# A change to a kernel

A Trainium2 kernel in Tile. Each change is traced through the code before it is run; then its result is given, and at the end why.

## The inputs

From the reference program:

~~~python
D_MODEL = 1024
BATCH = 1
SEQ = 512
DEPTH = 2
HEAD_DIM = 64
N_HEADS = D_MODEL // HEAD_DIM
BRANCH_WIDTH = N_HEADS * HEAD_DIM
N_MIXERS = 2
DILATED_PAIRS = ((128, 1), (512, 4), (2048, 16))
N_DIL_GROUPS = len(DILATED_PAIRS)
T5_BUCKETS = 32
T5_MAX_DISTANCE = 1024
GRID_W = 64
NA_ROWS = 8
NA_COLS = 16
NA_COL_BLOCK = 16
NA_SLAB = NA_COL_BLOCK + NA_COLS
RMS_EPS = 1e-6
NEG_INF = -1e30
N_A_LAYERS = (DEPTH + N_MIXERS - 1) // N_MIXERS
N_B_LAYERS = DEPTH // N_MIXERS
A_IN_COLS = N_DIL_GROUPS * 3 * BRANCH_WIDTH + BRANCH_WIDTH
B_IN_COLS = 4 * BRANCH_WIDTH
DEPTH_2 = 1
RWKV_HEADS = 8
RWKV_HEAD_DIM = 64
RWKV_WIDTH = RWKV_HEADS * RWKV_HEAD_DIM
DECAY_LORA = 64
ICLR_LORA = 64
GN_EPS = 64e-5
ATT_HEADS = 8
ATT_HEAD_DIM = 64
ATT_WIDTH = ATT_HEADS * ATT_HEAD_DIM
KV_LATENT = 128
IDX_HEADS = 8
IDX_HEAD_DIM = 64
TOPK_MAX = 256
Q_BLOCK = 128
NUM_BUCKETS = 32
MAX_DISTANCE = 128
NORM_EPS = 1e-6
N_SHIFT = 3 * RWKV_WIDTH + DECAY_LORA + ICLR_LORA
def setup_inputs(seed=0):
    out = dict(first_inputs(seed))
    for name, value in second_inputs(seed + 1).items():
        if name != "x":
            out[name + "_2"] = value
    return out
def setup_inputs(seed=0):
    import zlib
    import numpy as np
    out = dict(_drawn_inputs(seed))
    spreads = {}
    factors = {'norm_gain': 8.0,
     'a_q_gain': 8.0,
     'a_k_gain': 8.0,
     't5_bias': 8.0,
     'b_q_gain': 8.0,
     'b_k_gain': 8.0,
     'b_rpb': 7.016,
     'ada_b_2': 5.012,
     'norm_g_2': 4.584,
     'w2_2': 7.31,
     'a0_2': 2.811,
     'k_k_2': 49.984,
     'k_a_2': 4.95,
     'lnx_g_2': 64.0,
     'lnx_b_2': 200.0,
     'kv_norm_g_2': 24.944,
     'w_uk_2': 3.067,
     'rel_bias_2': 42.914,
     'w0_2': 3.783}
    for name, (base, spread) in spreads.items():
        noise = np.random.default_rng([zlib.crc32(name.encode()), seed]).standard_normal(out[name].shape)
        drawn = base * np.exp(spread * noise) if base else spread * noise
        out[name] = __import__('jax').numpy.asarray(drawn.astype(out[name].dtype))
    for name, factor in factors.items():
        out[name] = (out[name] * factor).astype(out[name].dtype)
    return out
~~~

## The kernel

This version passes the check below. Parts that the changes do not touch are left out, as marked.

~~~python
import math
from contextlib import ExitStack
import numpy as np
import concourse.bass as bass
import concourse.tile as tile
from concourse import mybir
F32 = mybir.dt.float32
F32R = mybir.dt.float32r
AF = mybir.ActivationFunctionType
ALU = mybir.AluOpType
AX = mybir.AxisListType
PSUM = bass.MemoryType.PSUM
DRAM = bass.MemoryType.DRAM
P = 128
S = 512
D = 1024
NT = S // P
KC = D // P
H = 16
DH = 64
EPS = 1e-6
GN_EPS = 64e-5
KAPPA = math.exp(-0.5)
BIG = 1.0e30
# ... lines 25 to 32 stand in the diff
    for k in dims:
        off += ap[k][0] * (ap[k][1] - 1)
        ap[k][0] = -ap[k][0]
    return bass.AP(tensor=v.tensor, offset=off, ap=ap)
def pv_cols():
    cols, n = {}, 0
    for name, w in (("ng0", 8), ("ng1", 8), ("ng2", 8), ("gqa", 3), ("gka", 3), ("gqb", 1), ("gkb", 1),
                    ("c", 8), ("adb_shift", 8), ("adb_scale", 8), ("mu_m", 1), ("mu_k", 4), ("mu_r", 4), ("mu_v", 4),
                    ("w0", 4), ("a0", 4), ("kk", 4), ("ka", 4), ("rk", 4), ("lng", 4), ("lnb", 4), ("kvg", 1)):
# ... lines 42 to 45 left out
class Build:
    def __init__(self, ctx, tc, a):
# ... lines 48 to 52 left out
        self.wp = pool("wp", 2)
        self.work = None
        self.small = pool("small", 4)
        self.ps = pool("ps", 1, PSUM)
        self.dram = pool("dram", 1, DRAM)
    def psum(self, tag, bufs, name):
        return self.ps.tile([P, 512], F32, tag=tag, bufs=bufs, name=name)
    def wk(self, tag, bufs, name, shape=(P, 512), dt=F32):
        return self.work.tile(list(shape), dt, tag=tag, bufs=bufs, name=name)
# ... lines 62 to 82 left out
    def rstd(self, ss, n, scale, name, which=0):
        nc = self.nc
        r = self.small.tile([P, n], F32, tag=f"rs{n}", name=f"rs_{name}")
        nc.scalar.activation(r, ss, AF.Ln, scale=scale, bias=self.eps[:, which:which + 1])
        nc.scalar.activation(r, r, AF.Exp, scale=-0.5)
        ms = self.small.tile([P, n], F32, tag=f"ms{n}", name=f"ms_{name}")
        nc.vector.tensor_scalar(ms, ss, scale, (EPS, GN_EPS)[which], op0=ALU.mult, op1=ALU.add)
# ... lines 90 to 94 left out
    def wload(self, src, name, width=512):
        nc = self.nc
        parts = []
        for h in range(KC // 2):
            raw = self.wp.tile([P, 2, 512], F32, tag="raw", bufs=3, name=f"raw_{name}_{h}")
            r = raw[:, :, :width]
            nc.sync.dma_start(r, src[:, 2 * h:2 * h + 2, :])
            hi = self.wp.tile([P, 2, 512], F32R, tag="hi", bufs=5, name=f"hi_{name}_{h}")
            lo = self.wp.tile([P, 2, 512], F32R, tag="lo", bufs=5, name=f"lo_{name}_{h}")
            nc.scalar.activation(hi[:, :, :width], r, AF.Copy)
            nc.vector.tensor_tensor(lo[:, :, :width], r, hi[:, :, :width], op=ALU.subtract)
            parts += [(hi[:, 0], lo[:, 0]), (hi[:, 1], lo[:, 1])]
        return parts
# ... lines 108 to 123 left out
    def norm_split(self, x, gain, name, place, tags=(("qk", 15), ("sq", 2), (P, 512))):
        nc = self.nc
        self.h1 = self.keep.tile([P, KC, PAD + S], F32R, tag="h1", name=f"h1_{name}")
        self.h2 = self.keep.tile([P, KC, PAD + S], F32R, tag="h2", name=f"h2_{name}")
# ... lines 128 to 163 left out
        ps = self.psum("tr", 3, "psF0")
# ... lines 165 to 168 left out
        ps = self.psum("tr", 3, "psF12")
# ... lines 170 to 192 left out
    def headnorm(self, ps, nh, name):
        nc = self.nc
        sq = self.wk("sq", 2, f"sq_{name}")
# ... lines 196 to 204 left out
    def act_tok(self, off, step=1):
# ... lines 206 to 209 left out
    def a_quad_proj(self, n):
        nc, a = self.nc, self.a
        q = {}
        for g in range(3):
# ... lines 214 to 217 left out
            for i in range(NT):
# ... lines 219 to 224 left out
                for pr in range(2):
# ... lines 226 to 229 left out
                    src = tr[:, 256 + P * pr:256 + P * pr + P]
                    if g == 0:
                        nc.scalar.activation(kt[pr][:, PAD + P * i:PAD + P * i + P], src, AF.Copy)
                        if i == 0:
                            nc.scalar.activation(kt[pr][:, PAD + S:], src[:, :PAD], AF.Copy)
                        if i == NT - 1:
                            nc.scalar.activation(kt[pr][:, :PAD], src[:, PAD:], AF.Copy)
                    else:
                        nc.scalar.activation(
                            kt[pr][:, :S].rearrange("p (r m) -> p r m", r=4)[:, :, 32 * i:32 * i + 32],
                            src.rearrange("p (m r) -> p r m", r=4), AF.Copy)
            q["q", g], q["k", g] = qt, kt
        w = self.wload(a["wA"][5 * n + 3], f"A{n}v")
        for r in range(4):
# ... lines 244 to 246 left out
            nc.scalar.activation(v, ps, AF.Copy)
            q["v12", r] = v
        w = self.wload(a["wA"][5 * n + 4], f"A{n}g")
        for j in range(2):
            v = self.wk("v", 9, f"V0_{n}{j}")
            for jj in range(2):
                ps = self.psum("pj", 2, f"pjAv0{n}{j}{jj}")
                self.proj(ps[:, :256], w, self.act_tok(P * (2 * j + jj)), 0, 256)
                nc.scalar.activation(v[:, 256 * jj:256 * jj + 256], ps[:, :256], AF.Copy)
            q["v0", j] = v
        for pr in range(2):
            ps = self.psum("pj", 2, f"pjAg{n}{pr}")
            self.projT(ps, w, self.mov_tok, 256 + P * pr)
            q["g", pr] = self.silu(ps, f"A{n}{pr}")
        return q
# ... lines 262 to 270 stand in the diff
        nc = self.nc
        L = self.wk("L", 3, f"L_{name}")
        mx = self.small.tile([P, 1], F32, tag="mx", name=f"mx_{name}")
        l2 = L[:, :n]
# ... lines 275 to 278 left out
        nc.vector.tensor_tensor_reduce(l2, p2, tab, 1.0, 3.0e38, ALU.add, ALU.min, mx)
        return L, mx
    def a_quad_attn(self, n, q):
# ... lines 282 to 286 left out
        for hh in range(4):
# ... lines 288 to 290 left out
            for i in range(NT):
                nm = f"A{h}_{i}"
                s = self.psum("s", 2, f"s_{nm}")
                qs = lambda g, c0, c1: q["q", g][pr][b:b + DH, P * i + c0:P * i + c1]
                nc.tensor.matmul(s[:, 0:256], qs(0, 0, P), q["k", 0][pr][b:b + DH, P * i:P * i + 256],
                                 start=True, stop=True)
                for g in (1, 2):
                    for r in range(4):
                        nc.tensor.matmul(s[32 * r:32 * r + 32, 255 + g::2], qs(g, 32 * r, 32 * r + 32),
                                         q["k", g][pr][b:b + DH, P * (3 - r):P * (3 - r) + P], start=True, stop=True,
                                         tile_position=(b, 32 * r))
# ... lines 302 to 304 left out
                L, mx = self.softmax_tail(s, tv, 512, nm)
# ... lines 306 to 309 left out
                for blk in range(4):
                    src = L[:, P * blk:P * blk + P] if blk < 2 else L[:, 254 + blk::2]
# ... lines 312 to 322 left out
                for g in (1, 2):
                    for r in range(4):
                        c = 256 * (g - 1) + DH * hh
                        nc.tensor.matmul(ov[32 * r:32 * r + 32], pT[:, 128 * (g + 1) + 32 * r:128 * (g + 1) + 32 * r + 32],
                                         q["v12", 3 - r][:, c:c + DH], start=False, stop=g == 2,
                                         tile_position=(0, 32 * r))
# ... lines 329 to 343 left out
    def split_act(self, yT, name, nk=KC):
        nc = self.nc
        h1 = self.keep.tile([P, KC, PAD + S], F32R, tag="h1", name=f"h1_{name}")
        h2 = self.keep.tile([P, KC, PAD + S], F32R, tag="h2", name=f"h2_{name}")
# ... lines 348 to 350 left out
        self.h1, self.h2 = h1, h2
# ... lines 352 to 442 left out
    def b_quad_attn(self, n, q):
        nc = self.nc
        rsum, outs = {}, {}
        for hh in range(4):
# ... lines 447 to 449 left out
            for t in range(4):
# ... lines 451 to 457 left out
                L, mx = self.softmax_tail(s, tab[:, 256 * v:256 * v + 256], 256, nm)
# ... lines 459 to 510 left out
                raw = self.wp.tile([P, 2, 512], F32, tag="raw", bufs=3, name=f"rawada_{name}{m}{h}")
# ... lines 512 to 521 left out
    def modulation(self):
# ... lines 523 to 526 left out
        nc.scalar.activation(ca, c, AF.Exp, scale=-1.0)
        nc.vector.tensor_scalar(ca, ca, 1.0, None, op0=ALU.add)
        nc.vector.reciprocal(ca, ca)
        nc.vector.tensor_tensor(ca, ca, c, op=ALU.mult)
        self.cact = ca
        ones = self.const.tile([P, P], F32, name="ones")
        nc.gpsimd.memset(ones, 1.0)
        self.ones = ones
        accs = self.ada(range(4), "qk", 15, "m")
        ps = self.psum("tr", 3, "psada")
        for m in range(16):
            nc.tensor.matmul(ps[:, m:m + 1], accs[m // 4][:, P * (m % 4):P * (m % 4) + P], ones[:, 0:1],
# ... lines 539 to 541 left out
        nc.vector.tensor_tensor(md[:, 0:8], ps[:, 0:8], self.pv[:, s0:s0 + 8], op=ALU.add)
        nc.vector.tensor_tensor(md[:, 8:16], ps[:, 8:16], self.pv[:, b0:b0 + 8], op=ALU.add)
        g0 = PV["ng2"][0]
        nc.vector.scalar_tensor_tensor(md[:, 8:16], md[:, 8:16], 1.0, self.pv[:, g0:g0 + 8], op0=ALU.add, op1=ALU.mult)
        self.mod = md
    def shift_mix(self, ps, mu, out, name):
        nc = self.nc
        p = self.wk("tmp", NTMP, f"p_{name}", (P, 520))
        nc.gpsimd.memset(p[:, 0:1], 0.0)
        nc.scalar.activation(p[:, 1:S + 1], ps, AF.Copy)
        d = self.wk("tmp", NTMP, f"d_{name}", (P, 520))
        nc.gpsimd.tensor_tensor(d[:, :S], p[:, :S], p[:, 1:S + 1], op=ALU.subtract)
        nc.vector.scalar_tensor_tensor(out, d[:, :S], mu, p[:, 1:S + 1], op0=ALU.mult, op1=ALU.add)
    def tmp(self, name):
# ... lines 556 to 567 stand in the diff
        ps = self.psum("pj", 2, f"pj_{name}")
        self.projT(ps, w, self.mov_tok, P * j)
# ... lines 570 to 582 stand in the diff
        self.nw0 = self.wk("nw0", 1, "nw0", (P, 16))
        c = PV["w0"][0]
        nc.vector.tensor_scalar(self.nw0[:, 0:4], self.pv[:, c:c + 4], -1.0, None, op0=ALU.mult)
        c = PV["a0"][0]
        nc.vector.tensor_scalar(self.nw0[:, 4:8], self.pv[:, c:c + 4], -1.0, None, op0=ALU.mult)
        c = PV["ka"][0]
        nc.vector.tensor_scalar(self.nw0[:, 8:12], self.pv[:, c:c + 4], -1.0, 1.0, op0=ALU.mult, op1=ALU.add)
    def rwkv_prep(self):
        nc, a = self.nc, self.a
        self.rwkv_consts()
        w = self.wload(a["wmisc"], "misc", 384)
        ps = self.feature_proj(w, 0, "wad")
# ... lines 595 to 597 left out
        nc.scalar.activation(th, th, AF.Exp, scale=2.0)
        nc.gpsimd.tensor_scalar(th, th, 1.0, None, op0=ALU.add)
        nc.vector.reciprocal(th, th)
        nc.vector.tensor_scalar(th, th, -2.0, 1.0, op0=ALU.mult, op1=ALU.add)
        ps = self.feature_proj(w, 1, "kiw")
        kiw = self.tmp("kiw")[:, :S]
        nc.scalar.activation(kiw[:64], ps[:64], AF.Copy)
        nc.scalar.activation(flip(kiw[64:].rearrange("p (i q) -> p i q", q=P), 2),
                             ps[64:].rearrange("p (i q) -> p i q", q=P), AF.Copy)
        self.kiT = self.wk("kiT", 1, "kiT")
        nc.sync.dma_start(self.kiT[:64], kiw[:64])
        nc.sync.dma_start(self.kiT[64:], kiw[:64])
        self.wi = self.wk("wi", 1, "wi", (P, NT * 8))
        tr = self.psum("tr", 3, "tr_wi")
        for i in range(NT):
# ... lines 613 to 615 left out
        ps = self.feature_proj(w, 2, "ckv")
        ckv = self.tmp("ckv")[:, :S]
        nc.scalar.activation(ckv, ps, AF.Copy)
        sq = self.tmp("ckvsq")[:, :S]
        nc.scalar.activation(sq, ps, AF.Square)
        pss = self.psum("tr", 3, "ss_ckv")
        nc.tensor.matmul(pss, self.ones, sq, start=True, stop=True)
        r = self.tmp("ckvr")[:, :S]
        self.rsqrt_wide(r, pss, 1.0 / P, EPS, "ckv")
# ... lines 625 to 629 left out
        wr_ = self.wload(a["wr2"], "r2")
        self.rkr = []
        for j in range(4):
            ps = self.feature_proj(wr_, j, f"r{j}")
            r = self.wk("rkr", 4, f"rkr{j}")
            self.shift_mix(ps, self.pvc("mu_r", j), r, f"r{j}")
            self.rkr.append(r)
        wk_ = self.wload(a["wk2"], "k2")
        for j in range(4):
# ... lines 639 to 645 stand in the diff
            for c in range(8):
                nc.vector.tensor_tensor_scan(cs3[:, c, 1:], self.onesrow[:, :64], sg[:, 64 * c:64 * c + 64], 0.0,
                                             ALU.mult, ALU.add)
            Di = self.tmp(f"Di{j}")[:, :S].rearrange("p (c t) -> p c t", t=64)
            nc.scalar.activation(Di, cs3[:, :, 1:], AF.Exp, scale=KAPPA)
            nc.scalar.activation(cs, cs, AF.Exp, scale=-KAPPA)
            Dd = cs3
            nc.vector.tensor_copy(self.Dc[:, 8 * j:8 * j + 8], Dd[:, :, 64])
# ... lines 654 to 660 stand in the diff
            kk = self.tmp(f"kk{j}")[:, :S]
            nc.vector.tensor_scalar(kk, k, self.pvc("kk", j), None, op0=ALU.mult)
# ... lines 663 to 669 stand in the diff
            nc.vector.scalar_tensor_tensor(self.ART[:, j, :, 0:64], c3(kk), -1.0, Dd[:, :, 0:64],
                                           op0=ALU.mult, op1=ALU.mult)
            bk = [self.wk("bk", 8, f"BKT{j}{x}", (P, 4, P)) for x in range(2)]
            nc.gpsimd.tensor_tensor(kk, kk, av, op=ALU.mult)
            nc.vector.tensor_scalar(av, av, self.pvc("ka", j), self.nw0[:, 8 + j:9 + j], op0=ALU.mult, op1=ALU.add)
            nc.vector.tensor_tensor(k, k, av, op=ALU.mult)
            for x in range(2):
                for o in range(2):
                    ce = slice(4 * x + o, 4 * x + 4, 2)
                    ko = 64 * o
                    nc.vector.tensor_tensor(bk[x][:, o::2, ko:ko + 64], c3(k)[:, ce], Di[:, ce], op=ALU.mult)
                    nc.vector.tensor_tensor(bk[x][:, o::2, 64 - ko:128 - ko], c3(kk)[:, ce], Di[:, ce], op=ALU.mult)
                for c in range(4):
                    self.BKT[j, 4 * x + c] = bk[x][:, c, :]
# ... lines 684 to 686 left out
        wv_ = self.wload(a["wv2"], "v2")
        self.vT = []
        for f in range(4):
            ps = self.feature_proj(wv_, f, f"v{f}")
            v = self.wk("vT", 4, f"vT{f}")
            self.shift_mix(ps, self.pvc("mu_v", f), v, f"v{f}")
            self.vT.append(v)
    def rsqrt_wide(self, r, pss, scale, eps, name):
        nc = self.nc
        ms = self.tmp(f"ms_{name}")[:, :S]
        nc.vector.tensor_scalar(ms, pss, scale, eps, op0=ALU.mult, op1=ALU.add)
        nc.scalar.activation(r, ms, AF.Ln)
        nc.scalar.activation(r, r, AF.Exp, scale=-0.5)
        self.newton(r, ms, name)
    def newton(self, r, ms, name):
        nc = self.nc
        t = self.tmp(f"nt_{name}")[:, :S]
        nc.gpsimd.tensor_tensor(t, r, r, op=ALU.mult)
        nc.vector.scalar_tensor_tensor(t, t, -0.5, ms, op0=ALU.mult, op1=ALU.mult)
        nc.vector.scalar_tensor_tensor(r, t, 1.5, r, op0=ALU.add, op1=ALU.mult)
    def rsqrt_clamped(self, r, pss, name):
        nc = self.nc
        ms = self.tmp(f"ms_{name}")[:, :S]
        nc.vector.tensor_scalar(ms, pss, 1e-24, None, op0=ALU.max)
# ... lines 711 to 716 stand in the diff
        units = [(c, j) for c in (2 * b, 2 * b + 1) for j in range(4)]
        tv = self.psum("tr", 3, f"trv{b}")
        for f in range(4):
            nc.tensor.transpose(tv[:, P * f:P * f + P], self.vT[f][:, P * b:P * b + P], self.ident)
        for c in (2 * b, 2 * b + 1):
            ko = 64 * (c % 2)
            gr = self.ctile(f"gr{c}", (P, 8, 64))
            lk = self.ctile(f"lk{c}", (P, 8, 64))
            for h2 in range(2):
                p0 = H2[h2]
                ps = self.psum("s", 2, f"gram{c}{h2}")
                for j in range(4):
                    nc.tensor.matmul(ps[:, P * j:P * j + P], self.BKT[j, c][p0:p0 + 64], self.ART[p0:p0 + 64, j, c, :],
                                     start=True, stop=True)
                g4 = ps.rearrange("p (u t) -> p u t", t=P)
                nc.vector.tensor_tensor(gr[:, h2::2, :], g4[:, :, 64:],
                                        self.incl[:, None, :].to_broadcast([P, 4, 64]), op=ALU.mult)
                nc.vector.tensor_tensor(lk[ko:ko + 64, h2::2, :], g4[ko:ko + 64, :, :64],
                                        self.strict[ko:ko + 64, None, :].to_broadcast([64, 4, 64]), op=ALU.mult)
            tr = self.psum("tr", 3, f"trbk{c}")
            for j in range(4):
                nc.tensor.transpose(tr[:, P * j:P * j + P], self.BKT[j, c], self.ident)
            bt = self.ctile(f"bt{c}")
            nc.scalar.activation(bt, tr, AF.Copy)
            vu = self.ctile(f"vu{c}", (P, 8, 64))
            nc.scalar.activation(vu[ko:ko + 64], tv[ko:ko + 64].rearrange("p (s v) -> p s v", v=64), AF.Copy)
            ps = self.psum("s", 2, f"lkv{c}")
            for j in range(4):
                for h2 in range(2):
                    p0 = H2[h2]
                    nc.tensor.matmul(ps[p0:p0 + 64, 64 * j:64 * j + 64], lk[ko:ko + 64, 2 * j + h2, :],
                                     vu[ko:ko + 64, self.slot(j, h2), :], start=True, stop=True, tile_position=(ko, p0))
            lv = self.tmp(f"lkv{c}")[:, :256]
            nc.scalar.activation(lv, ps[:, :256], AF.Copy)
            self.ch[c] = dict(gr=gr, lv=lv, bt=bt, vu=vu)
        mats = []
        for tr_ in range(2):
            ps = self.psum("tr", 3, f"L{b}{tr_}")
            for u, (c, j) in enumerate(units):
                for p0 in H2:
                    bo = 64 - 64 * (c % 2)
                    A, B = self.ART[p0:p0 + 64, j, c, :64], self.BKT[j, c][p0:p0 + 64, bo:bo + 64]
                    l, r = (B, A) if tr_ else (A, B)
                    nc.tensor.matmul(ps[p0:p0 + 64, 64 * u:64 * u + 64], l, r, start=True, stop=True,
                                     tile_position=(p0, p0))
            m = self.wk("li", NLI, f"Lm{b}{tr_}")
            nc.scalar.activation(m, ps, AF.Copy)
            mats.append(m)
        L, LT = mats
        X = self.wk("li", NLI, f"X{b}")
# ... lines 767 to 800 stand in the diff
    def slot(j, h2):
        return 4 * (j // 2) + 2 * h2 + j % 2
    def rwkv_step(self, c):
        nc = self.nc
        H2 = (0, 64)
        d = self.ch[c]
        ko = 64 * (c % 2)
        bo = 64 - ko
        vu = d["vu"]
        heads = [(j, h2) for j in range(4) for h2 in range(2)]
        slot = self.slot
        S0 = self.state
        if S0 is None:
            rs = d["lv"]
        else:
            rh = self.psum("s", 2, f"rh{c}")
            for j, h2 in heads:
                p0 = H2[h2]
                nc.tensor.matmul(rh[p0:p0 + 64, 64 * j:64 * j + 64], self.ART[p0:p0 + 64, j, c, :64],
                                 S0[p0:p0 + 64, 64 * j:64 * j + 64], start=True, stop=True, tile_position=(p0, p0))
            rs = self.tmp(f"rhs{c}")[:, :256]
            nc.vector.tensor_tensor(rs, rh[:, :256], d["lv"], op=ALU.add)
        for h2 in range(2):
            p0 = H2[h2]
            up = self.psum("s", 2, f"u{c}{h2}")
            for j in range(4):
                nc.tensor.matmul(up[bo:bo + 64, 64 * j:64 * j + 64], self.TT[c, j][p0:p0 + 64],
                                 rs[p0:p0 + 64, 64 * j:64 * j + 64], start=True, stop=True, tile_position=(p0, bo))
            dst = vu[bo:bo + 64].rearrange("p (a b x) v -> p b a x v", a=2, b=2)[:, h2]
            src = up[bo:bo + 64, :256].rearrange("p (a x v) -> p a x v", a=2, v=64)
            if h2:
                nc.scalar.activation(dst, src, AF.Copy)
            else:
                nc.vector.tensor_copy(dst, src)
        if c < 7:
            st = self.psum("s", 2, f"st{c}")
            for j, h2 in heads:
                p0 = H2[h2]
                nc.tensor.matmul(st[p0:p0 + 64, 64 * j:64 * j + 64], d["bt"][:, P * j + p0:P * j + p0 + 64],
                                 vu[:, slot(j, h2), :], start=True, stop=True, tile_position=(0, p0))
            S1 = self.tmp(f"S{c + 1}")[:, :256]
            dc = self.Dc.rearrange("p (j c) -> p j c", c=8)[:, :, c:c + 1].to_broadcast([P, 4, 64])
            v3 = lambda t: t.rearrange("p (j v) -> p j v", v=64)
            if S0 is None:
                nc.vector.tensor_tensor(v3(S1), v3(st[:, :256]), dc, op=ALU.mult)
            else:
                nc.vector.tensor_tensor(S1, st[:, :256], S0, op=ALU.add)
                nc.vector.tensor_tensor(v3(S1), v3(S1), dc, op=ALU.mult)
            self.state = S1
        y = self.psum("o", 1, f"y{c}")
        for j, h2 in heads:
            p0 = H2[h2]
            o = y[p0:p0 + 64, 64 * j:64 * j + 64]
            nc.tensor.matmul(o, d["gr"][:, 2 * j + h2, :], vu[:, slot(j, h2), :], start=True, stop=S0 is None,
                             tile_position=(0, p0))
# ... lines 856 to 865 left out
        sq = self.tmp(f"ysq{c}")[:, :256]
# ... lines 867 to 871 left out
        tr = self.psum("tr", 3, f"trya{c}")
# ... lines 873 to 878 left out
    def rwkv_bonus(self, b):
        nc = self.nc
        for o in range(2):
            ps = self.psum("tr", 3, f"bon{b}{o}")
            for f in (o, o + 2):
                p0 = 64 * o
                for x in range(2):
                    j = 2 * (f // 2) + x
                    nc.tensor.matmul(ps[64 * x:64 * x + 64, P * f:P * f + P], self.ones[p0:p0 + 64, :64],
                                     self.rkr[j][p0:p0 + 64, P * b:P * b + P], start=True, stop=True,
                                     tile_position=(p0, 64 * x))
            for f in (o, o + 2):
                v = self.vT[f][:, P * b:P * b + P]
                nc.vector.tensor_tensor(v, v, ps[:, P * f:P * f + P], op=ALU.mult)
                nc.vector.tensor_scalar(v, v, self.pvc("lnb", f), None, op0=ALU.add)
    def dsa_tables(self):
        nc, a = self.nc, self.a
        rb = self.wk("rb", 1, "rb", (32, 8))
        nc.sync.dma_start(rb, a["rel_bias"])
        self.fd = self.dram.tile([8, 640], F32, name="fd")
        for x, n in ((0, 512), (1, 128)):
            oh = self.tmp(f"ohD{x}")
            nc.sync.dma_start(oh[:32, :n], a["c_ohD"][:, 512 * x:512 * x + n])
            ps = self.psum("tr", 3, f"psFD{x}")
            nc.tensor.matmul(ps[:8, :n], rb, oh[:32, :n], start=True, stop=True)
            t = self.tmp(f"sFD{x}")
            nc.vector.tensor_scalar(t[:8, :n], ps[:8, :n], -1.0, None, op0=ALU.mult)
            nc.sync.dma_start(self.fd[:, 512 * x:512 * x + n], t[:8, :n])
    def dsa_proj(self):
        nc, a = self.nc, self.a
        wuk = self.tmp("wuk")[:, :S]
# ... lines 910 to 930 stand in the diff
            t = self.wk("li", NLI, f"kTd{j}")
            nc.scalar.activation(t, ps, AF.Copy)
            self.kT.append(t)
        for i in range(NT):
            ps = self.psum("tr", 3, f"vD{i}")
            nc.tensor.matmul(ps, self.latT[:, P * i:P * i + P], wuv, start=True, stop=True)
            t = self.wk("rkr", 4, f"vD{i}")
            nc.scalar.activation(t, ps, AF.Copy)
            self.vD.append(t)
# ... lines 940 to 957 stand in the diff
                nc.vector.tensor_scalar(sc[:, :n], t[:, :n], wi, None, op0=ALU.mult)
            else:
                nc.vector.scalar_tensor_tensor(sc[:, :n], t[:, :n], wi, sc[:, :n], op0=ALU.mult, op1=ALU.add)
        nc.gpsimd.affine_select(sc[:, n - P:n], sc[:, n - P:n], pattern=[[-1, P]], compare_op=ALU.is_ge,
                                fill=-2.9e38, base=P - 1, channel_multiplier=-1)
        for rnd in range(16):
            m8 = self.small.tile([P, 8], F32, tag="m8", name=f"m8_{i}{rnd}")
            nc.vector.max(m8, sc[:, :n])
            nc.vector.match_replace(sc[:, :n], m8, sc[:, :n], -3.3e38)
        nc.vector.tensor_scalar(sc[:, :n], sc[:, :n], -3.2e38, BIG, op0=ALU.is_gt, op1=ALU.mult)
        return sc
    def dsa_attn(self, i, mask):
        nc = self.nc
# ... lines 971 to 976 stand in the diff
            b = 64 * (h % 2)
            tb = self.ctile(f"tb_{nm}")
            nc.sync.dma_start(tb[:, :n], bass.AP(tensor=fd.tensor, offset=fd.offset + h * 640 + P * (3 - i),
# ... lines 980 to 986 stand in the diff
            nc.vector.tensor_tensor_reduce(L[:, :n], s[:, :n], tb[:, :n], 1.0, 3.0e38, ALU.add, ALU.min, mx)
            nc.scalar.activation(L[:, :n], L[:, :n], AF.Exp, bias=mx, scale=-1.0, accum_out=rs[:, h:h + 1])
            tr = self.psum("tr", 3, f"pT_{nm}")
            for blk in range(i + 1):
                nc.tensor.transpose(tr[:, P * blk:P * blk + P], L[:, P * blk:P * blk + P], self.ident)
            pT = self.ctile(f"pTs_{nm}")
            nc.vector.tensor_copy(pT[:, :n], tr[:, :n])
            o = self.psum("o", 1, f"o_{nm}")
            for blk in range(i + 1):
                nc.tensor.matmul(o[:, :DH], pT[:, P * blk:P * blk + P], self.vD[blk][:, DH * h:DH * h + DH],
                                 start=blk == 0, stop=blk == i)
            rr = self.small.tile([P, 1], F32, tag="rr", name=f"rr_{nm}")
            nc.vector.reciprocal(rr, rs[:, h:h + 1])
            nc.vector.tensor_scalar(y[:, DH * h:DH * h + DH], o[:, :DH], rr, None, op0=ALU.mult)
        tr = self.psum("tr", 3, f"yTD{i}")
        for j in range(4):
# ... lines 1003 to 1020 stand in the diff
        return g
    def merge(self):
        nc, a = self.nc, self.a
        h1 = self.keep.tile([P, KC, PAD + S], F32R, tag="h1", name="h1_y")
        h2 = self.keep.tile([P, KC, PAD + S], F32R, tag="h2", name="h2_y")
        for kc in range(8):
            g = self.gate_tile(kc, f"z{kc}")
            src = self.vT[kc] if kc < 4 else self.ybT[kc - 4]
            nc.vector.tensor_tensor(g, g, src, op=ALU.mult)
            nc.scalar.activation(h1[:, kc, PAD:], g, AF.Copy)
            nc.gpsimd.tensor_tensor(h2[:, kc, PAD:], g, h1[:, kc, PAD:], op=ALU.subtract)
        self.h1, self.h2 = h1, h2
        mT = self.keep.tile([P, KC, S], F32, tag="x", name="mT")
        for m in range(2):
            w = self.wload(a["wpab"][m], f"pab{m}")
            for j in range(4):
# ... lines 1037 to 1045 left out
                nc.gpsimd.tensor_tensor(mT[:, ft], mT[:, ft], gb, op=ALU.add)
# ... lines 1047 to 1059 left out
    def final(self, x2, rows):
# ... lines 1061 to 1065 left out
        for c in range(2):
            w = self.wload(a["wo2"][c], f"o2{c}")
            for i in range(NT):
                ps = self.psum("pj", 2, f"pjo{i}{c}")
                self.proj(ps, w, self.act_tok(PAD + P * i), 0, 512)
                t = self.tmp(f"res{i}{c}")[:, :S]
                nc.vector.tensor_tensor(t, ps, rows[c], op=ALU.mult)
                xs = x[:, i, 512 * c:512 * c + 512]
                nc.gpsimd.tensor_tensor(xs, xs, t, op=ALU.add)
# ... lines 1075 to 1077 left out
                t = self.tmp(f"fsq{i}{c}")[:, :S]
                nc.scalar.activation(t, xs, AF.Square, accum_out=self.fss[i][:, c:c + 1])
                if c == 1:
                    ss = self.small.tile([P, 1], F32, tag="xss", name=f"fs{i}")
                    nc.vector.tensor_tensor(ss, self.fss[i][:, 0:1], self.fss[i][:, 1:2], op=ALU.add)
# ... lines 1083 to 1087 left out
    def block2(self):
        nc, a = self.nc, self.a
        x2 = self.dram.tile([S, D], F32, name="x2")
        for i in range(NT):
            nc.sync.dma_start(x2[P * i:P * i + P, :], self.x[:, i, :])
        self.onesrow = self.ones
        self.norm_split(self.x, None, "2", lambda kc, t, ps: nc.scalar.activation(
# ... lines 1095 to 1114 stand in the diff
def body(tc, upto="all", **a):
    out = a["out"].rearrange("(i p) d -> p i d", p=P)
    with ExitStack() as ctx:
        b = Build(ctx, tc, a)
        b.constants()
# ... lines 1120 to 1128 left out
        with tc.tile_pool(name="work2", bufs=2, reuse_waits="tile") as b.work:
            b.block2()
def _t5_bucket(rel):
    half, exact = 16, 8
    n = np.abs(rel)
    big = exact + (np.log(np.maximum(n, 1).astype(np.float32) / exact) / math.log(1024 / exact) * (half - exact)).astype(np.int32)
    return np.where(rel > 0, half, 0) + np.where(n < exact, n, np.minimum(big, half - 1))
def _t5_bucket_2(dist):
    exact = 16
    big = exact + (np.log(np.maximum(dist, 1).astype(np.float32) / exact) / math.log(128 / exact) * (32 - exact)).astype(np.int32)
    return np.where(dist < exact, dist, np.minimum(big, 31))
def _one_hot(bucket, ok, rows):
    oh = np.zeros((rows + 1, bucket.size), np.float32)
# ... lines 1142 to 1144 left out
def constant_arrays():
    c = {"c_ident": np.eye(P, dtype=np.float32)}
    rel = np.arange(384) - 191
    c["c_oh0"] = _one_hot(_t5_bucket(rel), np.abs(rel) <= REACH, 32)
    u = np.arange(256) - 127
    c["c_oh12"] = np.concatenate([
        _one_hot(_t5_bucket(4 * u), np.abs(u) <= REACH, 32),
        _one_hot(_t5_bucket(4 * u), u % 4 == 0, 32)], axis=1)
    col = np.arange(16)
    ohb = np.zeros((3, 32, 16, 32), np.float32)
    for v, (cb, slab) in enumerate(((0, 0), (1, 8), (3, 32))):
        qc = 16 * cb + col[:, None]
        kc = slab + np.arange(32)[None, :]
# ... lines 1158 to 1163 left out
    dist = np.maximum(511 - np.arange(640), 0)
    ohd = np.zeros((32, 640), np.float32)
    ohd[_t5_bucket_2(dist), np.arange(640)] = 1.0
    c["c_ohD"] = ohd
    r, q = np.arange(64)[:, None], np.arange(64)[None, :]
    blocks = [r == q, r <= q, r < q]
    low = []
# ... lines 1171 to 1180 stand in the diff
    return np.ascontiguousarray(w.reshape(k // P, P, n // 512, 512).transpose(2, 1, 0, 3))
def _dup(v):
    return np.concatenate([v, v], axis=0)
def host_arrays(I):
    I = {k: np.asarray(v) for k, v in I.items()}
    A = {"x": I["x"][0]}
    w = I["a_w_in"][0]
    blk = lambda g, j, n: w[:, (3 * g + j) * D + 256 * n:(3 * g + j) * D + 256 * n + 256]
    cols = []
    for n in range(4):
        for g in range(3):
            cols += [blk(g, 0, n), blk(g, 1, n)]
        cols += [blk(1, 2, n), blk(2, 2, n), blk(0, 2, n), w[:, 9 * D + 256 * n:9 * D + 256 * n + 256]]
    A["wA"] = _chunks(np.concatenate(cols, axis=1))
    A["wAo"] = _chunks(I["a_w_out"][0])
    A["t5T"] = np.ascontiguousarray(I["t5_bias"].T)
# ... lines 1197 to 1200 left out
    A["wB"] = _chunks(np.concatenate(cols, axis=1))
    A["wBo"] = _chunks(I["b_w_out"][0])
    A["rpbT"] = np.ascontiguousarray(I["b_rpb"][0].reshape(H * 15, 31).T)
    w = I["w_in_2"][0]
    off = np.concatenate([[0], np.cumsum([512, 512, 512, 64, 64, 512, 512, 128, 512, 512, 64, 8, 1024, 1024])])
    part = lambda j: w[:, off[j]:off[j + 1]]
    misc = np.concatenate([part(3), part(4), part(10), part(11), np.zeros((D, 56), np.float32), part(7)], axis=1)
# ... lines 1208 to 1247 left out
~~~

## The check

Each version is built for the chip and then run in the instruction-level simulator with its race detector on. The run must end, and the outputs must be finite and agree with the reference within bounds. A version can fail by a data race, a semaphore race, a deadlock, NaN or inf, wrong values, a read of memory that it has not written, or a refusal by the build. The simulator fills memory that was never written with NaN and refuses most reads of bytes that still belong to an earlier tile. Tile gives a tile its slot at its first write; tiles of one tag take their slots in the order in which the code first writes them, while other ready work may be reordered; a deadlock over slots is found when the kernel is built. The race detector takes semaphore waits and drains, with what follows from them, as order. Queue order serves between TensorE's matmuls and transposes, except in the row-tile case below; on another engine it does not order a compute instruction's write after an earlier compute instruction's read, whatever the distance. It also counts as data races, when nothing orders them, two engines on one PSUM bank and 32-partition quadrant, reads included; two matmuls from different row tiles of one tiling mode into one bank and quadrant; and two Pool instructions in which different Q7 cores both read or both write the same 16 partitions, the cores being counted from each operand's start partition. A wait on an engine's compute instruction covers its earlier compute instructions. Most reads of SBUF or PSUM bytes last written under another tensor's name are refused, padding included.

## Change 1, to the kernel above

~~~diff
--- before.py
+++ after.py
@@ -25,8 +25,8 @@
 DILATION = (1, 4, 16)
 REACH = 64
 PAD = 64
-NTMP = 9
-NCH = 14
+NTMP = 8
+NCH = 12
 NLI = 6
 def flip(v, *dims):
     ap, off = [list(d) for d in v.ap], v.offset
@@ -262,9 +262,7 @@
     def silu(self, ps, name):
         nc = self.nc
         g = self.wk("gate", 4, f"g_{name}")
-        nc.scalar.activation(g, ps, AF.Exp, scale=-1.0)
-        nc.gpsimd.tensor_scalar(g, g, 1.0, None, op0=ALU.add)
-        nc.vector.reciprocal(g, g)
+        self.sigmoid(g, ps)
         nc.vector.tensor_tensor(g, g, ps, op=ALU.mult)
         return g
     def softmax_tail(self, ps, tab, n, name, pview=None):
@@ -556,12 +554,18 @@
         return self.wk("tmp", NTMP, name, (P, 520))
     def ctile(self, name, shape=(P, 512)):
         return self.wk("ch", NCH, name, shape)
-    def sigmoid(self, out, ps, name, bias=None, scale=-1.0):
+    def sigmoid(self, out, ps, bias=None):
         nc = self.nc
         if bias is None:
-            nc.scalar.activation(out, ps, AF.Exp, scale=scale)
+            nc.scalar.activation(out, ps, AF.Exp, scale=-1.0)
         else:
-            nc.scalar.activation(out, ps, AF.Exp, scale=scale, bias=bias)
+            nc.scalar.activation(out, ps, AF.Exp, scale=-1.0, bias=bias)
+        nc.vector.tensor_scalar(out, out, 2.0 ** 63, None, op0=ALU.min)
+        nc.scalar.activation(out, out, AF.Ln, bias=1.0)
+        nc.scalar.activation(out, out, AF.Exp, scale=-1.0)
+    def sigmoid_exact(self, out, ps, bias):
+        nc = self.nc
+        nc.scalar.activation(out, ps, AF.Exp, scale=-1.0, bias=bias)
         nc.gpsimd.tensor_scalar(out, out, 1.0, None, op0=ALU.add)
         nc.vector.reciprocal(out, out)
     def feature_proj(self, w, j, name):
@@ -570,13 +574,14 @@
         return ps
     def rwkv_consts(self):
         nc, a = self.nc, self.a
-        rc = self.wk("rwc", 1, "rwc", (P, 15 * 64 + P))
+        rc = self.wk("rwc", 1, "rwc", (P, 3 * 64))
         nc.sync.dma_start(rc, a["c_rw"])
+        rm = self.wk("rwm", 1, "rwm", (P, 12 * 64), mybir.dt.uint8)
+        nc.sync.dma_start(rm, a["c_rwm"])
         blk = lambda j: rc[:, 64 * j:64 * j + 64]
         self.id64, self.incl, self.strict = blk(0), blk(1), blk(2)
-        self.lower = [blk(3 + j) for j in range(6)]
-        self.upper = [blk(9 + j) for j in range(6)]
-        self.bones = rc[:, 15 * 64:]
+        self.lower = [rm[:, 64 * j:64 * j + 64] for j in range(6)]
+        self.upper = [rm[:, 64 * j + 384:64 * j + 448] for j in range(6)]
         w2 = self.wk("li", NLI, "w2a2")
         nc.sync.dma_start(w2, a["w2a2"])
         self.w2a2 = w2
@@ -639,7 +644,7 @@
             ps = self.psum("tr", 3, f"psw{j}")
             nc.tensor.matmul(ps, self.w2a2[:64, P * j:P * j + P], wad[:64], start=True, stop=True)
             sg = self.tmp(f"sg{j}")
-            self.sigmoid(sg[:, :S], ps, f"w{j}", bias=self.nw0[:, j:j + 1])
+            self.sigmoid_exact(sg[:, :S], ps, self.nw0[:, j:j + 1])
             cs = self.tmp(f"cs{j}")
             cs3 = cs.rearrange("p (c t) -> p c t", t=65)
             nc.gpsimd.memset(cs3[:, :, 0:1], 0.0)
@@ -654,7 +659,7 @@
             ps = self.psum("tr", 3, f"psa{j}")
             nc.tensor.matmul(ps, self.w2a2[64:, P * j:P * j + P], wad[64:], start=True, stop=True)
             av = self.tmp(f"av{j}")[:, :S]
-            self.sigmoid(av, ps, f"a{j}", bias=self.nw0[:, 4 + j:5 + j])
+            self.sigmoid_exact(av, ps, self.nw0[:, 4 + j:5 + j])
             ps = self.feature_proj(wk_, j, f"k{j}")
             k = self.tmp(f"k{j}")[:, :S]
             self.shift_mix(ps, self.pvc("mu_k", j), k, f"k{j}")
@@ -663,7 +668,9 @@
             sq = self.tmp(f"kksq{j}")[:, :S]
             nc.scalar.activation(sq, kk, AF.Square)
             pss = self.psum("tr", 3, f"ss_kk{j}")
-            nc.tensor.matmul(pss, self.bones, sq, start=True, stop=True)
+            for p0 in (0, 64):
+                nc.tensor.matmul(pss[p0:p0 + 64], self.ones[p0:p0 + 64, :64], sq[p0:p0 + 64], start=True, stop=True,
+                                 tile_position=(p0, p0))
             self.rsqrt_clamped(sq, pss, f"kk{j}")
             nc.vector.tensor_tensor(kk, kk, sq, op=ALU.mult)
             c3 = lambda v: v.rearrange("p (c t) -> p c t", t=64)
@@ -711,6 +718,12 @@
         nc.scalar.activation(r, ms, AF.Ln, scale=2.0 ** 32)
         nc.scalar.activation(r, r, AF.Exp, scale=-0.5, bias=self.eps[:, 2:3])
         self.newton(r, ms, name)
+    def unit_products(self, ps, l, r):
+        for u in range(8):
+            cs = slice(64 * u, 64 * u + 64)
+            for p0 in (0, 64):
+                self.nc.tensor.matmul(ps[p0:p0 + 64, cs], l[p0:p0 + 64, cs], r[p0:p0 + 64, cs],
+                                      start=True, stop=True, tile_position=(p0, p0))
     def rwkv_batch(self, b):
         nc = self.nc
         H2 = (0, 64)
@@ -767,34 +780,22 @@
         XT = self.wk("li", NLI, f"XT{b}")
         v3 = lambda t: t.rearrange("p (u t) -> p u t", t=64)
         bc = lambda m: m[:, None, :].to_broadcast([P, 8, 64])
-        I32 = mybir.dt.int32
         for t, src, m in ((X, L, self.lower), (XT, LT, self.upper)):
             nc.gpsimd.tensor_copy(v3(t), bc(self.id64))
-            nc.vector.copy_predicated(v3(t), bc(m[0].bitcast(I32)), v3(src))
+            nc.vector.copy_predicated(v3(t), bc(m[0]), v3(src))
         for lev in range(1, 6):
-            res = []
-            last = lev == 5
-            for tr_ in range(2):
-                if last and not tr_:
-                    continue
-                lt, x, xt = (L, XT, X) if tr_ else (LT, X, XT)
-                ps = self.psum("tr", 3, f"W{b}{lev}{tr_}")
-                for u in range(8):
-                    for p0 in H2:
-                        cs = slice(64 * u, 64 * u + 64)
-                        nc.tensor.matmul(ps[p0:p0 + 64, cs], lt[p0:p0 + 64, cs], x[p0:p0 + 64, cs],
-                                         start=True, stop=True, tile_position=(p0, p0))
-                wt = self.tmp(f"Ws{b}{lev}{tr_}")[:, :S]
-                nc.scalar.activation(wt, ps, AF.Copy)
-                ps = self.psum("tr", 3, f"Y{b}{lev}{tr_}")
-                for u in range(8):
-                    for p0 in H2:
-                        cs = slice(64 * u, 64 * u + 64)
-                        nc.tensor.matmul(ps[p0:p0 + 64, cs], xt[p0:p0 + 64, cs], wt[p0:p0 + 64, cs],
-                                         start=True, stop=True, tile_position=(p0, p0))
-                res.append((x, self.upper if tr_ else self.lower, ps))
-            for t, m, ps in res:
-                nc.vector.copy_predicated(v3(t), bc(m[lev].bitcast(I32)), v3(ps))
+            ps = self.psum("tr", 3, f"W{b}{lev}")
+            self.unit_products(ps, LT, X)
+            wt = self.tmp(f"Ws{b}{lev}")[:, :S]
+            nc.scalar.activation(wt, ps, AF.Copy)
+            ps = self.psum("tr", 3, f"YT{b}{lev}")
+            self.unit_products(ps, wt, XT)
+            if lev < 5:
+                ps2 = self.psum("tr", 3, f"Y{b}{lev}")
+                self.unit_products(ps2, XT, wt)
+                nc.vector.copy_predicated(v3(X), bc(self.lower[lev]), v3(ps2))
+            nc.vector.copy_predicated(v3(XT), bc(self.upper[lev]), v3(ps))
+            self.fill(1)
         for u, (c, j) in enumerate(units):
             self.TT[c, j] = XT[:, 64 * u:64 * u + 64]
     @staticmethod
@@ -910,21 +911,7 @@
         nc.sync.dma_start(wuk, a["w_uk"])
         wuv = self.tmp("wuv")[:, :S]
         nc.sync.dma_start(wuv, a["w_uv"])
-        self.kT, self.vD, self.qT, self.qiT = [], [], [], []
-        w = self.wload(a["wqi2"], "qi2")
-        for j in range(4):
-            ps = self.feature_proj(w, j, f"qi{j}")
-            t = self.wk("bk", 8, f"qiT{j}")
-            nc.scalar.activation(flip(t.rearrange("p (i q) -> p i q", q=P), 2), ps.rearrange("p (i q) -> p i q", q=P),
-                                 AF.Copy)
-            self.qiT.append(t)
-        w = self.wload(a["wq2"], "q2")
-        for j in range(4):
-            ps = self.feature_proj(w, j, f"q{j}")
-            t = self.wk("bk", 8, f"qT{j}")
-            nc.scalar.activation(flip(t.rearrange("p (i q) -> p i q", q=P), 2), ps.rearrange("p (i q) -> p i q", q=P),
-                                 AF.Copy, scale=-(DH ** -0.5))
-            self.qT.append(t)
+        self.kT, self.vD = [], []
         for j in range(4):
             ps = self.psum("tr", 3, f"kT{j}")
             nc.tensor.matmul(ps, wuk[:, P * j:P * j + P], self.latT, start=True, stop=True)
@@ -940,18 +927,19 @@
     def dsa_select(self, i):
         nc = self.nc
         n = P * (i + 1)
-        sc = self.ctile(f"sc{i}")
+        sc = self.mask[:, 64 * i * (i + 1):64 * i * (i + 1) + n]
         if i == 0:
             nc.gpsimd.memset(sc[:, :P], 0.0)
             nc.gpsimd.affine_select(sc[:, :P], sc[:, :P], pattern=[[-1, P]], compare_op=ALU.is_ge, fill=BIG,
                                     base=P - 1, channel_multiplier=-1)
             return sc
+        qi = self.q_tile(0, i, f"qi{i}")
         for h in range(8):
             b = 64 * (h % 2)
             ps = self.psum("s", 2, f"ix{i}{h}")
-            nc.tensor.matmul(ps[:, :n], self.qiT[h // 2][b:b + 64, P * i:P * i + P], self.kiT[b:b + 64, :n],
+            nc.tensor.matmul(ps[:, :n], qi[b:b + 64, h // 2], self.kiT[b:b + 64, :n],
                              start=True, stop=True)
-            t = self.ctile(f"ixr{i}{h}")
+            t = self.tmp(f"ixr{i}{h}")
             nc.scalar.activation(t[:, :n], ps[:, :n], AF.Relu)
             wi = self.wi[:, 8 * i + h:8 * i + h + 1]
             if h == 0:
@@ -971,6 +959,7 @@
         n = P * (i + 1)
         fd = self.fd
         y = self.ctile(f"yD{i}")
+        q = self.q_tile(4, i, f"q{i}")
         rs = self.small.tile([P, 8], F32, tag="rsD", name=f"rsD{i}")
         for h in range(8):
             nm = f"D{i}{h}"
@@ -980,7 +969,7 @@
                                                  ap=[[1, P], [1, n]]))
             nc.gpsimd.tensor_tensor(tb[:, :n], tb[:, :n], mask[:, :n], op=ALU.add)
             s = self.psum("s", 2, f"s_{nm}")
-            nc.tensor.matmul(s[:, :n], self.qT[h // 2][b:b + 64, P * i:P * i + P], self.kT[h // 2][b:b + 64, :n],
+            nc.tensor.matmul(s[:, :n], q[b:b + 64, h // 2], self.kT[h // 2][b:b + 64, :n],
                              start=True, stop=True)
             L = self.ctile(f"L_{nm}")
             mx = self.small.tile([P, 1], F32, tag="mx", name=f"mx_{nm}")
@@ -1003,18 +992,45 @@
             nc.tensor.transpose(tr[:, P * j:P * j + P], y[:, P * j:P * j + P], self.ident)
         for j in range(4):
             nc.scalar.activation(flip(self.ybT[j][:, P * i:P * i + P], 1), tr[:, P * j:P * j + P], AF.Copy)
-    def gates(self):
+    def fill(self, n):
+        for _ in range(n):
+            if self.fillers:
+                self.fillers.pop(0)()
+    def side_projections(self):
         nc, a = self.nc, self.a
         self.gd = self.dram.tile([24, P, S], F32, name="gd")
-        for m in range(6):
-            w = self.wload(a["wg2"][m], f"g2{m}")
-            for j in range(4):
-                ps = self.feature_proj(w, j, f"g{m}{j}")
-                g = self.tmp(f"g_{m}{j}")[:, :S]
-                self.sigmoid(g, ps, f"g{m}{j}")
+        self.qd = self.dram.tile([8, P, S], F32, name="qd")
+        hold = {}
+        def tile_of(key, src, j, finish):
+            def step():
+                if j == 0:
+                    hold[key] = self.wload(src, key)
+                ps = self.feature_proj(hold[key], j, f"{key}{j}")
+                t = self.tmp(f"o_{key}{j}")[:, :S]
+                finish(t, ps, j)
+            return step
+        def queries(base, scale):
+            def finish(t, ps, j):
+                v = lambda z: z.rearrange("p (i q) -> p i q", q=P)
+                nc.scalar.activation(flip(v(t), 2), v(ps), AF.Copy, scale=scale)
+                nc.sync.dma_start(self.qd[base + j], t)
+            return finish
+        def gate(m):
+            def finish(t, ps, j):
+                self.sigmoid(t, ps)
                 if m < 2:
-                    nc.vector.tensor_tensor(g, g, ps, op=ALU.mult)
-                nc.sync.dma_start(self.gd[4 * m + j], g)
+                    nc.vector.tensor_tensor(t, t, ps, op=ALU.mult)
+                nc.sync.dma_start(self.gd[4 * m + j], t)
+            return finish
+        todo = [("qi2", a["wqi2"], queries(0, 1.0))]
+        todo += [(f"g2{m}", a["wg2"][m], gate(m)) for m in range(2)]
+        todo += [("q2", a["wq2"], queries(4, -(DH ** -0.5)))]
+        todo += [(f"g2{m}", a["wg2"][m], gate(m)) for m in range(2, 6)]
+        self.fillers = [tile_of(k, w, j, f) for k, w, f in todo for j in range(4)]
+    def q_tile(self, base, i, name):
+        t = self.wk("qd", 2, f"qd_{name}", (P, 4, P))
+        self.nc.sync.dma_start(t, self.qd[base:base + 4, :, P * i:P * i + P].rearrange("j p q -> p j q"))
+        return t
     def gate_tile(self, j, name):
         g = self.tmp(f"gl_{name}")[:, :S]
         self.nc.sync.dma_start(g, self.gd[j])
@@ -1095,20 +1111,26 @@
             t, ps, AF.Identity, scale=self.mod[:, 8 + kc:9 + kc], bias=self.mod[:, kc:kc + 1]),
             (("bk", 8), ("tmp", NTMP), (P, 520)))
         self.ch, self.TT, self.state = {}, {}, None
+        self.side_projections()
         self.rwkv_prep()
+        self.dsa_tables()
+        self.fill(4)
         for b in range(5):
             if b < 4:
                 self.rwkv_batch(b)
                 self.rwkv_bonus(b)
             if b > 0:
                 self.rwkv_step(2 * b - 2)
+                self.fill(1)
                 self.rwkv_step(2 * b - 1)
-        self.dsa_tables()
+                self.fill(1)
+        self.mask = self.wk("mask", 1, "mask", (P, 1280))
+        masks = [self.dsa_select(i) for i in range(NT)]
         self.dsa_proj()
+        self.fill(len(self.fillers))
         self.ybT = [self.ctile(f"ybT{j}") for j in range(4)]
         for i in range(NT):
-            self.dsa_attn(i, self.dsa_select(i))
-        self.gates()
+            self.dsa_attn(i, masks[i])
         rows = self.gate_row()
         self.merge()
         self.final(x2, rows)
@@ -1171,10 +1193,9 @@
     for lev in range(6):
         s = 1 << lev
         low.append((r // (2 * s) == q // (2 * s)) & (r // s % 2 == 1) & (q // s % 2 == 0))
-    blocks += low + [m.T for m in low]
+    c["c_rwm"] = np.tile(np.concatenate(low + [m.T for m in low], axis=1).astype(np.uint8), (2, 1))
     rw = np.tile(np.concatenate(blocks, axis=1).astype(np.float32), (2, 1))
-    p = np.arange(P)
-    c["c_rw"] = np.concatenate([rw, (p[:, None] // 64 == p[None, :] // 64).astype(np.float32)], axis=1)
+    c["c_rw"] = rw
     return c
 def _chunks(w):
     k, n = w.shape
~~~

### Trace

1. The diff, in order.
- `NTMP` 9 to 8 and `NCH` 14 to 12: slots of tags "tmp" and "ch".
- `silu` and `sigmoid`: clamp, then Ln and Exp on ScalarE; `sigmoid_exact` keeps the Pool add and the reciprocal.
- `rwkv_consts`: "rwc" shrinks to (P, 192); new uint8 "rwm" (P, 768); `bones` goes.
- `rwkv_prep`: the `bones` matmul becomes two 64x64 tiles over `self.ones`.
- `unit_products` and the `lev` loop: fewer products, three "tr" banks, one `wt`, a `fill(1)`.
- `dsa_proj`, `dsa_select`, `dsa_attn`: queries come through DRAM `qd` and tag "qd"; masks live in one "mask" tile; `ixr` moves to "tmp".
- `gates` becomes fillers; `block2` is reordered; the host array `c_rwm` is added.

2. Sigmoid numerics. The `min` with 2^63 bounds the Exp, Ln(1 + 2^63) is about 43.7, and Exp(-43.7) is about 1e-19. In `silu`, ps times that is near zero, as it should be. For strongly positive ps the Exp goes to 0 and the result to 1. Both ends are finite.

3. Masks. `c_rwm` is six lower blocks then six transposed, tiled to (128, 768). `rm[:, 64*j+384:64*j+448]` for j=5 ends at 768. Uint8 replaces fp32 bits viewed as int32; nonzero selects in both. VectorE reads SBUF masks. The tile is filled by its own DMA before any read.

4. Head sums of `kk`. Each p0 uses `self.ones[p0:p0+64, :64]`, `sq[p0:p0+64]` and output `pss[p0:p0+64]` at tile (p0, p0). The two row tiles write different quadrants, 0-1 and 2-3, so they share no bank and quadrant pair. The sums equal those of the block-diagonal ones matrix.

5. Inverse loop. `W` = L X needs `LT` as stationary operand: `unit_products(ps, LT, X)` does that. `YT` = wt^T XT = (X W)^T, and `Y` = XT^T wt = X W. `ps2` is computed before either predicated copy changes X or XT. At lev 5 only XT is updated, and `TT` takes XT alone. The three "tr" tiles per level fit the three slots, since W is released after the ScalarE copy. The algebra closes.

6. Fillers. `hold[key]` takes four hi and four lo slots of five. The next `wload` comes at j==0 of the next key, after the previous key's four feature products in code order. `rwkv_prep` finishes its own loads before `fill(4)`, and `dsa_proj` now has none. With 32 fillers, `fill(4)` writes all of `qi2` before any `q_tile(0, ...)`; `q2` is fillers 12 to 15, done by `fill(len(self.fillers))` at the latest before `dsa_attn`. Each DRAM write therefore precedes its read.

7. Mask offsets. 64*i*(i+1) gives 0, 128, 384, 768, with widths 128, 256, 384, 512, ending at 1280. There is no overlap.

8. "tmp" with 8 slots. In loop j of `rwkv_prep`, at `newton`, these are live: cs (read later as `Dd`), Di, av, k, kk, sq (the result r), ms and nt. That is 8. Whether `wad` is a ninth depends on left-out lines, so this stays open. In the batches, up to four `lv`, one state, one wt and one filler tile give 7, which fits.

9. "ch" with 12 slots. The question: does anything hold more than 12 at once? `rwkv_batch` writes, for each c, `gr`, `lk`, `bt`, `vu` in that order. `self.ch[c] = dict(gr=gr, lv=lv, bt=bt, vu=vu)` keeps gr, bt and vu until `rwkv_step(c)`; `lv` is "tmp". `lk` is released only after the `lkv` matmuls, which read `lk` and `vu` together.

10. By hand. Batch 0, c=0: four written, lk released, 3 held. c=1: up to 7, then 6 held. In `block2` at b=1, `rwkv_batch(1)` precedes `rwkv_step(0)`, so the 6 stay. c=2: gr 7, lk 8, bt 9, vu 10; lk is released after `lkv2`, leaving 9. c=3: gr 10, lk 11, bt 12, vu 13. The old 14 covered 13; 12 does not.

11. Can one of the twelve be released another way? `lk3` needs `lkv3`, whose moving operand is `vu3`, the tile without a slot. The gr, bt and vu of chunks 0 and 1 are read by steps 0 and 1: gr in the `y` matmul, bt in `st`, vu in both. Those of 2 and 3 are needed by later steps still.

12. Could the scheduler hoist `rwkv_step(0)` ahead? There `S0` is None, so `rs = d["lv"]` and no "tmp" tile is needed for it. But `up = self.psum("s", 2, f"u{c}{h2}")` is of tag "s", and `ps = self.psum("s", 2, f"lkv{c}")` for c=3 comes before it in code order. Tiles of one tag are first written in that order, so `u00` cannot be written before `lkv3`, and `lkv3` needs `vu3`. Step 0's `vu` rows written from `up`, and hence its `st` and `y`, wait as well. The cycle is vu3, a "ch" slot, step 0, u00, lkv3, vu3. Nothing outside it breaks it: the fillers take "pj", "tmp" and "wp" only.

13. Space. "qd" adds 4096 bytes, "mask" 5120 and "rwm" 768; "rwc" gives back 3584, "tmp" 2080 and "ch" 4096. Growth is 224 bytes per partition, and the total cannot be formed from the printed lines.

14. Weighing. The arithmetic, the DRAM order and the tile positions hold. The 13th "ch" tile at c=3 has no slot on any schedule, so the build is expected to find a slot deadlock in the second batch, or earlier if `wad` is also in "tmp". Nothing certain comes before it.

Verdict before the run: it deadlocks (chance of passing: 4 in 100).

### Result

The version deadlocked.

~~~text
DeadlockException: Deadlock detected!
Tile qd_qi3_15004 (needed by I-15005, InstDMACopy from kernel.py::1032) is waiting for a slot of tag 'qd' of pool 'work2' (bufs=2); all of that tag's slots are held by qd_qi1_14816, qd_qi2_14910.
Tile hi_q2_1_12652 (needed by I-12654, InstActivation from kernel.py::104) is waiting for a slot of tag 'hi' of pool 'wp' (bufs=5); all of that tag's slots are held by hi_g21_0_12135, hi_g21_1_12141, hi_g21_2_12147, hi_g21_3_12153, hi_q2_0_12646.
Tile raw_g22_0_13147 (needed by I-13148, InstDMACopy from kernel.py::101) is waiting for a slot of tag 'raw' of pool 'wp' (bufs=3); all of that tag's slots are held by raw_q2_1_12650, raw_q2_2_12656, raw_q2_3_12662.
Tile vu3_12271 (needed by I-12272, InstActivation from kernel.py::755) is waiting for a slot of tag 'ch' of pool 'work2' (bufs=12); all of that tag's slots are held by bt0_11629, bt1_11665, bt2_12233, bt3_12269, gr0_11608, gr1_11644, gr2_12212, gr3_12248, lk3_12249, vu0_11631, vu1_11667, vu2_12235.
Tile pj_g213_12557 (needed by I-12558, InstMatmult from kernel.py::121) is waiting for a slot of tag 'pj' of pool 'ps' (bufs=2); all of that tag's slots are held by pj_g211_12383, pj_g212_12470.
If the tiles on a line above must be live at the same time, raise bufs= for their tag or give some of them another tag.
  line 1265, in kernel: with tile.TileContext(nc) as tc:
~~~

## Trying a fix

Step 10 found it: vu3 is the thirteenth tile of tag "ch" (bufs=12), and lk3 is among the holders. Step 11's lk3 is brief scratch, so moving `lk` to tag "tmp" leaves exactly twelve long-lived tiles and needs no additional space, unlike raising `NCH`.

~~~diff
--- before.py
+++ after.py
@@ -735,5 +735,5 @@
             ko = 64 * (c % 2)
             gr = self.ctile(f"gr{c}", (P, 8, 64))
-            lk = self.ctile(f"lk{c}", (P, 8, 64))
+            lk = self.wk("tmp", NTMP, f"lk{c}", (P, 8, 64))
             for h2 in range(2):
                 p0 = H2[h2]
~~~

With gr, bt and vu of four chunks, tag "ch" peaks at 12 and vu3 gets a slot. The 2048 bytes of `lk` fit a 2080-byte "tmp" slot. When lv5 is written, "tmp" holds lv2 to lv5 and one state: five of eight, before wt. Left-out tiles of `rwkv_step` might add some. The remaining risk lies in later code that the deadlock hid: accuracy of the Ln and Exp sigmoid, and the uint8 masks. Chance of passing: 80 in 100.

The patched version passed the check.

The pass confirms that twelve "ch" slots suffice once `lk` is in "tmp"; the patched version was not run on a chip. The patch cures the fault. The smaller `NTMP` and `NCH`, the fillers and the masks all stay. What it gives up is room in "tmp", where `lk` may now wait for filler or step tiles. Raising `NCH` to 13 would take 2048 bytes more per partition, and step 13 could not form the total; it was not run.

## Why change 1 failed

The deciding rule is the check's own: a tile keeps its slot until its last use, tiles of one tag are first written in code order, and a cycle over slots is found when the kernel is built. `block2` builds batch 1 before it runs step 0, in the passing kernel as well. There `NCH = 14` covered the thirteen tiles of step 10 with one slot to spare.

On a chip. The build stops while the instructions are being ordered, so no program exists and nothing reaches a chip.

The trace in hindsight. The forecast was right, by the real cause. Steps 9 to 12 decided it: the hand count reaches the waiting tile, and step 12 shuts the way out through step 0 with the order of tag "s".

Step 8 left open whether `wad` is a ninth "tmp" tile, because those lines are left out. The message has no "tmp" line and shows batch 1 reached, so that doubt did not stop this build. The patched version then passed with eight "tmp" slots and `lk` added to them. It also passed the numerics and DRAM order of steps 2 to 7, which the deadlocked build never reached.

To carry over. When a change lowers `bufs` of a tag, count by hand the tiles of that tag live at the peak; here it lies where one batch is built before the previous one is consumed. Then check whether the consumer could run early, or is held behind the waiting tile by the write order of another shared tag.
